# A change to a kernel

A Trainium2 kernel in Tile. Each change is traced through the code before it is run; then its result is given, and at the end why.

## The inputs

From the reference program:

~~~python
D_MODEL = 1024
BATCH = 1
SEQ = 2048
DEPTH = 1
GRID_W = 64
CTX_LEN = 256
D_MIX = D_MODEL
EPS = 1e-6
A_GROUPS = 4
A_WIDTH = D_MIX // 2
A_GROUP_DIM = A_WIDTH // A_GROUPS
CHUNK_A = 128
ROWS_PER_CHUNK = CHUNK_A // GRID_W
B_HEADS = 4
B_WIDTH = D_MIX - A_WIDTH
B_DV = B_WIDTH // B_HEADS
B_DK = B_DV // 2
B_KEY_WIDTH = B_HEADS * B_DK
GATE_RANK = 16
GATE_TAU = 16.0
CHUNK_B = 64
N_GROUPS = 8
EXPERTS_PER_GROUP = 8
N_EXPERTS = N_GROUPS * EXPERTS_PER_GROUP
TOP_K = 2
D_EXPERT = D_MODEL // 2
MOE_BLOCK = 128
OFF_AU = 0
OFF_AV = OFF_AU + A_WIDTH
OFF_BQ = OFF_AV + A_WIDTH
OFF_BR = OFF_BQ + B_KEY_WIDTH
OFF_BK = OFF_BR + B_WIDTH
OFF_BV = OFF_BK + B_KEY_WIDTH
OFF_BG = OFF_BV + B_WIDTH
D_IN = OFF_BG + 2 * GATE_RANK
kernel_name = 'hymba_gmlp_gla_hmoe_dit'
_drawn_inputs = setup_inputs
def setup_inputs(seed: int = 0) -> dict:
    key = jax.random.key(seed)
    ks = jax.random.split(key, 32)
    L, D = DEPTH, D_MODEL
    nrm = lambda k, shape, s: jax.random.normal(k, shape, jnp.float32) * s
    return {
        'x': nrm(ks[0], (BATCH, SEQ, D), 1.0),
        'c': nrm(ks[1], (BATCH, D), 1.0),
        'ctx': nrm(ks[2], (BATCH, CTX_LEN, D), 1.0),
        'c_ctx': nrm(ks[3], (D,), 1.0),
        'w_mod': nrm(ks[4], (L, D, 6 * D), 0.5 * D ** -0.5),
        'b_mod': nrm(ks[5], (L, 6 * D), 0.01),
        'g_norm1': 1.0 + nrm(ks[6], (L, D), 0.01),
        'w_in': nrm(ks[7], (L, D, D_IN), D ** -0.5),
        'ln_v_g': 1.0 + nrm(ks[8], (L, A_WIDTH), 0.01),
        'ln_v_b': nrm(ks[9], (L, A_WIDTH), 0.01),
        'w_sp': nrm(ks[10], (L, A_GROUPS, CHUNK_A, CHUNK_A), CHUNK_A ** -0.5),
        'b_sp': 1.0 + nrm(ks[11], (L, A_GROUPS, CHUNK_A), 0.01),
        'w_gate_up': nrm(ks[12], (L, 2, GATE_RANK, B_KEY_WIDTH), GATE_RANK ** -0.5),
        'b_gate': nrm(ks[13], (L, 2, B_KEY_WIDTH), 0.01),
        'g_gla': 1.0 + nrm(ks[14], (L, B_WIDTH), 0.01),
        'w_out': nrm(ks[15], (L, D_MIX, D), D_MIX ** -0.5),
        'g_norm2': 1.0 + nrm(ks[16], (L, D), 0.01),
        'w_router_g': nrm(ks[17], (L, D, N_GROUPS), D ** -0.5),
        'b_router_g': nrm(ks[18], (L, N_GROUPS), 0.01),
        'w_router_e': nrm(ks[19], (L, D, N_EXPERTS), D ** -0.5),
        'b_router_e': nrm(ks[20], (L, N_EXPERTS), 0.01),
        'w1': nrm(ks[21], (L, N_EXPERTS, D, D_EXPERT), D ** -0.5),
        'w3': nrm(ks[22], (L, N_EXPERTS, D, D_EXPERT), D ** -0.5),
        'w2': nrm(ks[23], (L, N_EXPERTS, D_EXPERT, D), D_EXPERT ** -0.5),
        'g_final': 1.0 + nrm(ks[24], (D,), 0.01),
    }
def setup_inputs(seed=0):
    import zlib
    import numpy as np
    out = dict(_drawn_inputs(seed))
    spreads = {}
    factors = {'ctx': 6.405,
     'c_ctx': 8.0,
     'b_mod': 4.192,
     'g_norm1': 8.0,
     'ln_v_g': 8.0,
     'ln_v_b': 8.0,
     'b_sp': 8.0,
     'b_gate': 8.0,
     'g_gla': 8.0,
     'g_norm2': 8.0,
     'b_router_g': 8.0,
     'b_router_e': 25.258,
     'g_final': 31.505}
    for name, (base, spread) in spreads.items():
        noise = np.random.default_rng([zlib.crc32(name.encode()), seed]).standard_normal(out[name].shape)
        drawn = base * np.exp(spread * noise) if base else spread * noise
        out[name] = __import__('jax').numpy.asarray(drawn.astype(out[name].dtype))
    for name, factor in factors.items():
        out[name] = (out[name] * factor).astype(out[name].dtype)
    return out
~~~

## The kernel

This version passes the check below. Parts that the changes do not touch are left out, as marked.

~~~python
from contextlib import ExitStack
import concourse.bass as bass
import concourse.tile as tile
from concourse import mybir
from concourse._compat import with_exitstack
F32 = mybir.dt.float32
F32R = mybir.dt.float32r
BF = mybir.dt.bfloat16
I32 = mybir.dt.int32
U32 = mybir.dt.uint32
AF = mybir.ActivationFunctionType
OP = mybir.AluOpType
AX = mybir.AxisListType
P = 128
S, D, LC = 2048, 1024, 256
KD = D // P
NT, NCT = S // P, LC // P
NP, NCP = NT // 2, NCT // 2
H, DK, DV, CB = 4, 64, 128, 64
G, NE, EG, F = 8, 64, 8, 512
KF = F // P
EPS = 1e-6
RS_C = 2.0 ** -65.56
@with_exitstack
def kernel_body(ctx: ExitStack, tc: tile.TileContext, a: dict, out: bass.AP):
    nc = tc.nc
    vec, act, pool, pe, sp = nc.vector, nc.scalar, nc.gpsimd, nc.tensor, nc.sync
    ctx.enter_context(tc.manual_schedule())
    const = ctx.enter_context(tc.tile_pool(name="const", bufs=1))
    dram = ctx.enter_context(tc.tile_pool(name="dram", bufs=1, space=bass.MemoryType.DRAM))
    ps1 = ExitStack()
    psp = ps1.enter_context(tc.tile_pool(name="ps", bufs=1, space=bass.MemoryType.PSUM))
    wa = ctx.enter_context(tc.tile_pool(name="wa", bufs=14))
    wb = ctx.enter_context(tc.tile_pool(name="wb", bufs=16))
    p1s = ExitStack()
    p1k = p1s.enter_context(tc.tile_pool(name="p1k", bufs=1))
    p1x = p1s.enter_context(tc.tile_pool(name="p1x", bufs=4))
    NB = {"tp": 2, "mm": 4, "aux": 2}
    def pt(tag, shape, name):
        return psp.tile(list(shape), F32, name=name, tag=tag, bufs=NB[tag])
    def dt(name, shape):
        return dram.tile(list(shape), F32, name=name)
# ... lines 43 to 49 left out
    bcD = dt("bcD", [4, D])
    tabD = dt("tabD", [NE * S, 2])
    def rsqrt(sm, dst, src, scale, n):
        x = sm.tile([P, n], F32, name="rs_x", tag=f"rs_x{n}", bufs=2)
        t = sm.tile([P, n], F32, name="rs_t", tag=f"rs_t{n}", bufs=2)
        vec.tensor_scalar(x, src, scale, EPS, op0=OP.mult, op1=OP.add)
        vec.tensor_scalar(t.bitcast(I32), x.bitcast(I32), 1, 0x7FFFFFFF,
                          op0=OP.logical_shift_right, op1=OP.bitwise_xor)
        vec.tensor_scalar(dst, t, RS_C, None, op0=OP.mult)
        for _ in range(3):
            vec.scalar_tensor_tensor(t, dst, -0.5, dst, op0=OP.mult, op1=OP.mult)
            vec.tensor_tensor(t, t, x, op=OP.mult)
            vec.scalar_tensor_tensor(dst, t, 1.5, dst, op0=OP.add, op1=OP.mult)
    def split_w(raw, hi, lo):
        act.activation(hi, raw, AF.Copy)
        vec.tensor_tensor(lo, raw, hi.bitcast(F32), op=OP.subtract)
    def mm3(o, lh, ll, wh, wl, start, stop):
        pe.matmul(o, lh, wh, start=start, stop=False)
        pe.matmul(o, lh, wl, start=False, stop=False)
        pe.matmul(o, ll, wh, start=False, stop=stop)
    def wraw(stg, src, n, per, cols, tag="x", bufs=2):
        out_ = []
        for k0 in range(0, n, per):
            m = min(per, n - k0)
            raw = stg.tile([P, m, cols], F32, name="raw", tag=tag, bufs=bufs)
            sp.dma_start(out=raw, in_=src[:, k0:k0 + m])
            out_.append(raw)
        return out_
    def wsplit1(raw, wp, hs, ls):
        m, cols = raw.shape[1], raw.shape[2]
        hi = wp.tile([P, m, cols], F32R, name="hi", tag="w")
        lo = wp.tile([P, m, cols], F32R, name="lo", tag="w")
        split_w(raw, hi, lo)
        hs += [hi[:, i] for i in range(m)]
        ls += [lo[:, i] for i in range(m)]
    def cload(name, shape, src=None, dt=F32, p=const):
        t = p.tile(list(shape), dt, name=name)
        sp.dma_start(out=t, in_=a[name] if src is None else src)
        return t
    es = ExitStack()
    wk = es.enter_context(tc.tile_pool(name="p1a", bufs=1))
    XT = {}
    def xload(pr):
        isc = pr < 0
        XT[pr] = []
        for t in range(2):
            x = wk.tile([P, D], F32, name="x", tag="x", bufs=2)
            r0 = (2 * (pr + NCP if isc else pr) + t) * P
            sp.dma_start(out=x, in_=(a["ctx"] if isc else a["x"])[r0:r0 + P])
            XT[pr].append(x)
    cs = cload("cs", [P, KD, 2])
    sig = const.tile([P, KD, 2], F32, name="sig")
    act.activation(sig, cs, AF.Silu)
    aT = const.tile([P, KD, 2], F32, name="aT")
    shT = const.tile([P, KD, 2], F32, name="shT")
    mrow = wa.tile([2, 2, 512], F32, name="mrow0", tag="w"), wa.tile([2, 2, 512], F32, name="mrow1", tag="w")
    bmod = wa.tile([2, D], F32, name="bmod0", tag="w"), wa.tile([2, D], F32, name="bmod1", tag="w")
    mtile = [wb.tile([P, D], F32, name="wt", tag="w") for _ in range(2 * KD)]
# ... lines 108 to 110 left out
        sp.dma_start(out=mtile[i], in_=a["w_modA"][i // KD, i % KD])
# ... lines 112 to 115 left out
    sp.dma_start(out=bmod[1], in_=a["b_mod"][:, D:2 * D].to_broadcast([2, D]))
    g1T = cload("g1T", [P, KD], p=p1k)
    cst = cload("cst", [P, 7 * P])
    ident, tri_f, tri_b, str_f, str_b, low, ones = (cst[:, i * P:(i + 1) * P] for i in range(7))
    raw_v = wraw(wb, a["w_v"], KD, 2, 512, "w", 16)
    trs = wk.tile([P, 4, P], F32R, name="trs")
# ... lines 122 to 124 left out
    wuw = wk.tile([98, H, 2, DK], F32, name="wuw", tag="la")
# ... lines 126 to 130 left out
        sp.dma_start(out=wuw[96:98, :, d, :],
                     in_=a["b_gate"][d:d + 1].rearrange("r (h k) -> r h k", h=H).to_broadcast([2, H, DK]))
    wuw = wuw.rearrange("r h d k -> r (h d k)")
    wup = wk.tile([98, 512], F32R, name="wup")
    wuh = wk.tile([98, 512], F32R, name="wuh", tag="lah")
    isb = wk.tile([98, 2], F32, name="isb")
# ... lines 137 to 140 left out
    dec = p1k.tile([P, 2 * (NT + NCT), H], F32, name="dec")
    qh, ql, rh, rl = [], [], [], []
    kgh, kgl, vh, vl, uh, ul, ah, al = ([] for _ in range(8))
    zgT = [wk.tile([98, P], F32R, name=f"zgT{i}") for i in range(2)]
    for z in zgT:
        vec.memset(z[96:98].bitcast(F32), 1.0)
    sf = [wk.tile([64, 512], F32, name=f"sf{i}") for i in range(2)]
    vec.memset(sf[0], 0.0)
    tt = wk.tile([P, 4, P], F32, name="tt")
    wsp = wk.tile([P, 4, P], F32, name="wsp")
    lng = wk.tile([P, 4], F32, name="lng")
    nsf = 0
    SSQ = {}
    def xsq(pr):
        ss = SSQ[pr] = wk.tile([P, 2], F32, name="ss", tag="ss")
        for t in range(2):
            sq = wk.tile([P, D], BF, name="sq", tag="ke")
            act.activation(sq, XT[pr][t], AF.Square, accum_out=ss[:, t:t + 1])
    def xnorm(pr):
        rs = wk.tile([P, 2], F32, name="rs", tag="rs")
        rsqrt(wk, rs, SSQ[pr], 1.0 / D, 2)
        for t in range(2):
            vec.tensor_scalar(XT[pr][t], XT[pr][t], rs[:, t:t + 1], None, op0=OP.mult)
    XH, XL = {}, {}
    def xhl_new(pr, g):
        for X, n in ((XH, "xh"), (XL, "xl")):
            if g == 0:
                X[pr] = []
            X[pr].append(p1x.tile([P, 2, 256], F32R, name=n, tag=n))
        return XH[pr][-1], XL[pr][-1]
    def xtr(pr, g):
# ... lines 172 to 178 left out
        xf = wk.tile([P, 2, 256], F32, name="xf", tag="xf", bufs=2)
# ... lines 180 to 187 left out
    LHL = {}
    KG, PV, KZ, VV, LA, PB, PR, KDt, KE = ({} for _ in range(9))
    def lhs(pr, t, k):
        ts = slice(t * P, (t + 1) * P)
        return XH[pr][k // 2][:, k % 2, ts], XL[pr][k // 2][:, k % 2, ts]
    def kv_mm(pr, t, k0, k1):
        ti = 2 * pr + t
# ... lines 195 to 201 left out
        if k1 == KD:
            kz = KZ[ti] = wk.tile([P, 352], F32, name="kz", tag="kz", bufs=2)
            act.activation(kz[:, 0:288], KG[ti], AF.Copy)
            zh = wk.tile([P, 32], F32R, name="zh", tag="zh")
# ... lines 206 to 208 left out
            VV[ti] = wk.tile([P, 512], F32, name="vv", tag="vv", bufs=2)
# ... lines 210 to 212 left out
    def zg_t(ti):
        pz = pt("tp", [96, P], "pz")
        pe.transpose(pz, KZ[ti][:, 256:352], ident)
        vec.tensor_copy(zgT[ti % 2][0:96], pz)
    def lg_mm(ti):
        lg = pt("aux", [P, 512], "lg")
        pe.matmul(lg, zgT[ti % 2], wup, start=True, stop=True)
        LA[ti] = wk.tile([P, 512], F32, name="la", tag="la")
        e1 = wk.tile([P, 512], F32, name="e1", tag="e1")
        act.activation(e1, lg, AF.Abs)
        act.activation(e1, e1, AF.Exp, scale=-1.0)
        act.activation(e1, e1, AF.Ln, bias=1.0)
        vec.scalar_tensor_tensor(LA[ti], lg, 0.0, e1, op0=OP.min, op1=OP.subtract)
        LHL[ti] = [wk.tile([P, 512], F32R, name=n, tag=n) for n in ("lah", "lal")]
        split_w(LA[ti], *LHL[ti])
    def pb_mm(ti):
# ... lines 229 to 232 left out
        def sums(ps, tri):
            for d in range(2):
                for i in range(2):
                    pe.matmul(ps[:, d], tri[d], lav[i][:, d], start=i == 0, stop=i == 1)
# ... lines 237 to 245 left out
        if not isc:
            en = wk.tile([P, 2, H, DK], F32, name="en", tag="e1")
            act.activation(en, pb, AF.Exp, scale=-1.0)
            KE[ti] = wk.tile([P, H, 2, DK], F32, name="ke", tag="ke")
            for d in range(2):
                vec.tensor_tensor(KE[ti][:, :, d], kk, en[:, d], op=OP.mult)
        er = wk.tile([P, 2, H, DK], F32, name="er", tag="er")
        act.activation(er, pr_, AF.Exp)
        KDt[ti] = wk.tile([P, H, 2, DK], F32, name="kd", tag="kd")
        for d in range(2):
            vec.tensor_tensor(KDt[ti][:, :, d], kk, er[:, d], op=OP.mult)
        if not isc:
            eb = wk.tile([P, 512], F32, name="eb", tag="lal")
# ... lines 259 to 261 left out
    def pk_tr(ti):
        pk = pt("tp", [P, 512], "pk")
        for h in range(H):
            pe.transpose(pk[:, h * P:(h + 1) * P], KE[ti][:, h].rearrange("p d k -> p (d k)"), ident)
        kt = wk.tile([P, 512], F32, name="kt", tag="er")
        vec.tensor_copy(kt, pk)
        pool.dma_start(out=kveD[ti, :, 0:512], in_=kt)
    def pkv_mm(ti):
        nonlocal nsf
        ci = 2 * (ti + NCT)
        for c in range(2):
# ... lines 273 to 282 left out
            kb = wk.tile([P, 512], F32, name="kb", tag="kb", bufs=2)
# ... lines 284 to 289 left out
    sc = [p1k.tile([P, 512], F32, name=f"sc{i}") for i in range(2)]
    pool.memset(sc[0][64:128], 0.0)
    nsb = 0
    def back(ci, tag="kbb"):
        nonlocal nsb
        s0, s1 = sc[nsb % len(sc)], sc[(nsb + 1) % len(sc)]
        nsb += 1
        kb = wk.tile([P, 512], F32, name="kbb", tag=tag, bufs=2)
        sp.dma_start(out=kb[64:128], in_=kvbD[ci])
        for h in range(H):
            hs = slice(h * P, (h + 1) * P)
            pool.tensor_scalar(s1[64:128, hs], s0[64:128, hs], dec[64:128, ci, h:h + 1], None, op0=OP.mult)
        pool.tensor_tensor(s1[64:128], s1[64:128], kb[64:128], op=OP.add)
    T = NT - 1
    PU, PAV, GU, GA = {}, {}, {}, {}
    def u_mm(pr, cp, i):
        if i == 0:
            PU[pr, cp] = pt("mm", [P, 2, 256], "pu")
        cs_ = slice((2 * cp + i) * P, (2 * cp + i + 1) * P)
        for k in range(KD):
            mm3(PU[pr, cp][:, i], uh[k][:, cs_], ul[k][:, cs_], XH[pr][k // 2][:, k % 2], XL[pr][k // 2][:, k % 2],
                k == 0, k == KD - 1)
    def u_gelu(pr, cp):
        GU[cp] = wk.tile([P, 2, 256], F32, name="gu", tag="gu", bufs=2)
        act.activation(GU[cp], PU[pr, cp], AF.Gelu_apprx_tanh)
    def av_mm(pr, t, k0, k1):
        if k0 == 0:
            PAV[t] = pt("mm", [P, 512], "pav")
        for k in range(k0, k1):
            lh, ll = lhs(pr, t, k)
            mm3(PAV[t], lh, ll, ah[k], al[k], k == 0, k == KD - 1)
    def av_ln(t):
        ga = GA[t] = wk.tile([P, 4, P], F32, name="ga", tag="ga", bufs=2)
        act.activation(ga, PAV[t], AF.Gelu_apprx_tanh)
        st = wk.tile([P, 4, 6], F32, name="st", tag="st")
        mv = wk.tile([P, 4, 2], F32, name="mv", tag="mv")
# ... lines 326 to 329 left out
        rs = wk.tile([P, 4], F32, name="rs4", tag="rs4")
# ... lines 331 to 333 left out
    def psx_mm(pr, t):
        ti, ga = 2 * pr + t, GA[t]
# ... lines 336 to 339 left out
        if ti < T:
            mf = wk.tile([P, 4, P], F32, name="mf", tag="mf")
        else:
            mf = wb.tile([P, 4, P], F32, name="mf", tag="w")
# ... lines 344 to 380 left out
    def ua_load(i):
        src, k = (a["w_u"], i) if i < KD else (a["w_av"], i - KD)
        raw = wk.tile([P, 512], F32, name="raw", tag="gu" if i % 4 < 2 else "ga", bufs=2)
        sp.dma_start(out=raw, in_=src[:, k])
        raw_ua.append(raw)
    def ua_split(i):
        hs, ls = (uh, ul) if i < 4 else (ah, al)
        hi = wb.tile([P, 2, 512], F32R, name="hi", tag="w")
        lo = wb.tile([P, 2, 512], F32R, name="lo", tag="w")
        for j in range(2):
            split_w(raw_ua[2 * i + j], hi[:, j], lo[:, j])
            hs.append(hi[:, j])
            ls.append(lo[:, j])
    lnb = wk.tile([P, 512], F32, name="lnb", tag="er")
    bsp = wk.tile([1, 512], F32, name="bsp", tag="mf")
    sp.dma_start(out=wsp, in_=a["w_spT"])
    sp.dma_start(out=lng, in_=a["lngT"])
    sp.dma_start(out=lnb, in_=a["ln_v_b"].to_broadcast([P, 512]))
    sp.dma_start(out=bsp, in_=a["b_sp"])
# ... lines 400 to 498 left out
    QP, RP, KVE, SS = {}, {}, {}, {T: [None, None]}
    def c_s0(ti, c):
        SS[ti][c] = sc[nsb % len(sc)]
        sp.dma_start(out=SS[ti][c][0:64], in_=sD[2 * ti + c])
    def c_kv(ti):
        if ti == T:
            KVE[ti] = [wb.tile([P, 512], F32, name=f"kve{i}", tag="w") for i in range(3)]
        else:
            KVE[ti] = [wk.tile([P, 512], F32, name=f"kve{i}", tag=f"kve{i}", bufs=2) for i in range(3)]
        for i in (2, 0, 1):
            sp.dma_start(out=KVE[ti][i], in_=kveD[ti, :, i * 512:(i + 1) * 512])
    def q_mm(ti):
        QP[ti] = pt("mm", [P, 256], "pq")
        for k in range(KD):
            mm3(QP[ti], *lhs(ti // 2, ti % 2, k), qh[k], ql[k], k == 0, k == KD - 1)
    def r_mm(ti, k0, k1):
        if k0 == 0:
            RP[ti] = pt("mm", [P, 512], "prr")
        for k in range(k0, k1):
            mm3(RP[ti], *lhs(ti // 2, ti % 2, k), rh[k], rl[k], k == 0, k == KD - 1)
# ... lines 519 to 533 left out
    W, WT = {}, []
    NW, NR = 25, 28
    def wload(n):
        for m in range(len(W), min(n, len(seq))):
            if m < NR:
                WT.append((wa if m < 14 else wb if m < NW else wk).tile([P, D], F32, name=f"we{m}", tag="w" if m < NW else f"we{m}"))
            e, k = seq[m]
            W[e, k] = WT[m % NR]
            sp.dma_start(out=W[e, k], in_=a["w_e"][e, :, k * D:(k + 1) * D])
    es = ExitStack()
    wk = es.enter_context(tc.tile_pool(name="p1c", bufs=1))
    atf = wk.tile([P, H, P], F32, name="atf")
    atb = wk.tile([P, H, P], F32, name="atb")
    pool.memset(atf, 0.0)
    pool.memset(atb, 0.0)
    sc += [wk.tile([P, 512], F32, name=f"sc{i}") for i in range(2, 5)]
    nsb = 1
    back(2 * (T + NCT))
    QE, QT, AT, SR, PO, BO, XF = ({} for _ in range(7))
    def c_x(pr):
        XF[pr] = []
        for i in range(2):
            xf = wk.tile([P, 4, 256], F32, name="xfc", tag="x", bufs=2)
            sp.dma_start(out=xf, in_=xD[pr, :, 4 * i:4 * i + 4])
            XF[pr].append(xf)
    def c_split(pr, g):
        split_w(XF[pr][g // 2][:, 2 * (g % 2):2 * (g % 2) + 2], *xhl_new(pr, g))
    def c_st(ti):
        SS[ti] = [None, None]
        for c in (1, 0):
            c_s0(ti, c)
            if 2 * ti + c:
                back(2 * (ti + NCT) + c)
    def c_q(ti):
        pq = QP[ti]
        qe = QE[ti] = wk.tile([P, H, 2, DK], F32, name="qe", tag="qe")
        ebv = KVE[ti][2].rearrange("p (d h k) -> p d h k", d=2, h=H)
        for d in range(2):
            vec.scalar_tensor_tensor(qe[:, :, d], pq.rearrange("p (h k) -> p h k", h=H), DK ** -0.5, ebv[:, d],
                                     op0=OP.mult, op1=OP.mult)
    def c_r(ti):
        SR[ti] = wk.tile([P, 512], F32, name="sr", tag="sr", bufs=2)
        act.activation(SR[ti], RP[ti], AF.Silu)
    def c_qt(ti):
        pqt = pt("tp", [P, H, P], "pqt")
        for h in range(H):
            pe.transpose(pqt[:, h], QE[ti][:, h].rearrange("p d k -> p (d k)"), ident)
        QT[ti] = wk.tile([P, H, P], F32, name="qt", tag="qt", bufs=2)
        act.activation(QT[ti], pqt, AF.Copy)
    def c_att(ti):
# ... lines 584 to 593 left out
        AT[ti] = wk.tile([P, H, P], F32, name="at", tag="at")
        vec.tensor_tensor(AT[ti], atf, atb, op=OP.add)
    def c_o(ti):
# ... lines 597 to 604 left out
        ss = wk.tile([P, H], F32, name="ss4", tag="ss4")
        jk = wk.tile([P, H, P], BF, name="jk", tag="jk")
        for h in range(H):
            act.activation(jk[:, h], po[:, h], AF.Square, accum_out=ss[:, h:h + 1])
        rs = wk.tile([P, H], F32, name="rs4c", tag="rs4c")
        rsqrt(wk, rs, ss, 1.0 / DV, H)
        bo = BO[ti] = wk.tile([P, H, P], F32, name="bo", tag="bo")
# ... lines 612 to 614 left out
    def c_bt(ti):
        pbt = pt("tp", [P, H, P], "pbt")
        for h in range(H):
            pe.transpose(pbt[:, h], BO[ti][:, h], ident)
        if ti:
            mf = wk.tile([P, H, P], F32, name="mfc", tag="mfc")
        else:
            mf = wa.tile([P, H, P], F32, name="mfc", tag="w")
        for h in range(H):
            act.activation(mf[:, h], pbt[:, h], AF.Copy, scale=ggl[:, h:h + 1])
        act.dma_start(out=mxD[ti, :, 4:8], in_=mf)
    MW, RO = {}, {}
    def mod2_load(i, pl=wb):
        for k in range(2 * i, 2 * i + 2):
            wt = MW[k // KD, k % KD] = pl.tile([P, D], F32, name="wt2", tag="w")
            sp.dma_start(out=wt, in_=a["w_modB"][k // KD, k % KD])
    macc = None
    g1b = wk.tile([P, D], F32, name="g1b")
    def mod2(i):
        nonlocal macc
        grp, k0 = i // 4, (i % 4) * 2
        if k0 == 0:
            macc = wk.tile([P, D], F32, name="macc", tag="macc") if grp < 3 else wa.tile([P, D], F32, name="macc", tag="w")
            vec.memset(macc, 0.0)
            sp.dma_start(out=macc[0:1], in_=a["b_mod"][:, (2 + grp) * D:(3 + grp) * D])
        for k in range(k0, k0 + 2):
            wt = MW.pop((grp, k))
            vec.scalar_tensor_tensor(macc, wt, sig[:, k, 0:1], macc, op0=OP.mult, op1=OP.add)
    def mod2_mm(i):
        grp, k0 = i // 4, (i % 4) * 2
        if k0 == 6:
            bct = g1b if grp == 0 else wa.tile([P, D], F32, name="bct", tag="w")
            if grp == 2:
                gn2 = wb.tile([P, D], F32, name="gn2", tag="w")
                sp.dma_start(out=gn2, in_=a["g_norm2"].to_broadcast([P, D]))
            for j in range(2):
                c = slice(j * 512, (j + 1) * 512)
                pm = pt("mm", [P, 512], "pm2")
                pe.matmul(pm, ones, macc[:, c], start=True, stop=True)
                if grp == 2:
                    vec.scalar_tensor_tensor(bct[:, c], pm, 1.0, gn2[:, c], op0=OP.add, op1=OP.mult)
                else:
                    vec.tensor_copy(bct[:, c], pm)
            if grp:
                pool.dma_start(out=bcD[grp:grp + 1], in_=bct[0:1])
    oh_, ol_ = [], []
    def wo_load(k):
        RO[k] = wa.tile([P, D], F32, name="rawo", tag="w")
        sp.dma_start(out=RO[k], in_=a["w_o"][:, k])
        pool.tensor_tensor(RO[k], RO[k], g1b, op=OP.mult)
    def wo(k):
        raw = RO.pop(k)
        hi = wb.tile([P, D], F32R, name="hi", tag="w")
        lo = wb.tile([P, D], F32R, name="lo", tag="w")
        split_w(raw, hi, lo)
        oh_.append(hi)
        ol_.append(lo)
    MX, MF, XR, PM = {}, [], {}, {}
    def d_x(ti, pl=None, tag="xd"):
        x = XR[ti] = (pl or wk).tile([P, D], F32, name="xd", tag=tag, **({} if pl else {"bufs": 2}))
        sp.dma_start(out=x, in_=a["x"][ti * P:(ti + 1) * P])
    def d_mm(ti, j, k0=0, k1=KD):
        mh, ml = MX[ti]
        c = slice(j * 512, (j + 1) * 512)
        if k0 == 0:
            PM[ti, j] = pt("mm", [P, 512], "pmx")
        pm = PM[ti, j]
        for k in range(k0, k1):
            mm3(pm, mh[:, k], ml[:, k], oh_[k][:, c], ol_[k][:, c], k == 0, k == KD - 1)
    NQ = 12
# ... lines 685 to 694 left out
    for it in range(NT):
        ti = T - it
# ... lines 697 to 734 left out
        if it == NT - 3:
            for i in range(2):
                mf = wk.tile([P, KD, P], F32, name="mfd", tag="x", bufs=2)
                sp.dma_start(out=mf, in_=mxD[T - i])
                MF.append(mf)
        if it == NT - 2:
            for i in range(2):
                MX[T - i] = [wa.tile([P, KD, P], F32R, name=f"mx{j}", tag="w") for j in range(2)]
# ... lines 743 to 749 left out
    coh = const.tile([P, NE], F32, name="coh")
    vec.memset(coh, 0.0)
    es = ExitStack()
    wk = es.enter_context(tc.tile_pool(name="p1d", bufs=1))
    bc = [wk.tile([P, D], F32, name=f"bc{i}") for i in range(2)]
    wr = wk.tile([P, KD, G + NE], F32, name="wr")
    br = wk.tile([P, G + NE], F32, name="br")
    iota = wk.tile([P, NE], F32, name="iota")
    HH, HN, HT = ({} for _ in range(3))
    def d_load(ti):
        mf = wk.tile([P, KD, P], F32, name="mfd", tag="x", bufs=2)
        sp.dma_start(out=mf, in_=mxD[ti])
        mh = wk.tile([P, KD, P], F32R, name="mhd", tag="mhd", bufs=2)
        ml = wk.tile([P, KD, P], F32R, name="mld", tag="mld", bufs=2)
        act.activation(mh, mf, AF.Copy)
        pool.tensor_tensor(ml, mf, mh.bitcast(F32), op=OP.subtract)
        MX[ti] = mh, ml
    for i in range(2):
        sp.dma_start(out=bc[i], in_=bcD[1 + i:2 + i].to_broadcast([P, D]))
    sh2b, a2b = bc
    pos = wk.tile([P, 2 * P], F32, name="pos")
    pool.iota(pos, pattern=[[1, 2 * P]], base=0, channel_multiplier=0, allow_small_or_imprecise_dtypes=True)
    tok1 = wk.tile([P, NT], F32, name="tok1")
    pool.iota(tok1, pattern=[[P, NT]], base=1, channel_multiplier=1, allow_small_or_imprecise_dtypes=True)
    off = wk.tile([P, 1], F32, name="off")
    vec.tensor_scalar(off, tok1[:, 0:1], float(S), None, op0=OP.add)
    sp.dma_start(out=wr, in_=a["w_r72"])
    sh2T = wk.tile([P, KD], F32, name="sh2T")
    br2 = wk.tile([P, G + NE], F32, name="br2")
    sp.dma_start(out=iota, in_=a["iota"])
    sp.dma_start(out=br, in_=a["b_r72"].to_broadcast([P, G + NE]))
    ti_f = wk.tile([P, 512, 2], F32, name="ti_f", tag="ht")
# ... lines 782 to 787 left out
    tok = wk.tile([P, NT], F32, name="tok")
    pool.iota(tok, pattern=[[P, NT]], base=0, channel_multiplier=1, allow_small_or_imprecise_dtypes=True)
    def d_mix(ti, j):
        if j == 0:
            HH[ti] = wk.tile([P, D], F32, name="hd", tag="hd", bufs=2)
        c = slice(j * 512, (j + 1) * 512)
        if (ti, j) not in PM:
            d_mm(ti, j)
        vec.tensor_tensor(HH[ti][:, c], PM[ti, j], XR[ti][:, c], op=OP.add)
    def d_norm(ti):
        h = HH[ti]
        pool.dma_start(out=accD[ti * P:(ti + 1) * P], in_=h)
        ss = wk.tile([P, 1], F32, name="ssd", tag="ssd")
        hn = HN[ti] = wk.tile([P, D], F32, name="hn", tag="hn")
# ... lines 802 to 806 left out
        rs = wk.tile([P, 1], F32, name="rsd", tag="rsd")
        rsqrt(wk, rs, ss, 1.0 / D, 1)
        vec.scalar_tensor_tensor(hn, h, rs, a2b, op0=OP.mult, op1=OP.mult)
        pool.tensor_tensor(hn, hn, sh2b, op=OP.add)
        pool.dma_start(out=hnD[ti * P:(ti + 1) * P], in_=hn)
    def d_norm0(ss):
        rs = wk.tile([P, 1], F32, name="rsd", tag="rsd")
        rsqrt(wk, rs, ss, 1.0 / D, 1)
        act.activation(XR[0], HN[0], AF.Copy, scale=rs)
        pool.tensor_tensor(XR[0], XR[0], sh2b, op=OP.add)
        pool.dma_start(out=hnD[0:P], in_=XR[0])
        return rs
    def d_tr(ti):
        ht = HT[ti] = wk.tile([P, KD, P], F32, name="ht", tag="ht")
        for q in range(2):
            tp = pt("tp", [P, 4, P], "tpd")
            for i in range(4):
                c = 4 * q + i
                pe.transpose(tp[:, i], HN[ti][:, c * P:(c + 1) * P], ident)
            act.activation(ht[:, 4 * q:4 * q + 4], tp, AF.Copy)
    RT = {}
    sm = lambda n, w=1, dt=F32: wk.tile([P, w], dt, name=n, tag=n)
    PL = {}
    def d_logit(ti):
        pl = PL[ti] = pt("aux", [P, G + NE], "pl")
        for k in range(KD):
            pe.matmul(pl, HT[ti][:, k], wr[:, k], start=k == 0, stop=k == KD - 1)
    def d_route(ti, rs=None):
        L = wk.tile([P, G + NE], F32, name="L", tag="L")
        if rs is None:
            vec.tensor_tensor(L, PL[ti], br, op=OP.add)
        else:
            vec.scalar_tensor_tensor(L, PL[ti], rs, br2, op0=OP.mult, op1=OP.add)
        gm, gi, gif = sm("gm", 8), sm("gi", 8, U32), sm("gif")
        vec.max(gm, L[:, 0:8])
        vec.max_index(gi, gm, L[:, 0:8])
        vec.tensor_copy(gif, gi[:, 0:1])
        nm, se, eg = sm("nm"), sm("se"), sm("eg", 8)
        og, mk = sm("og", 8), wk.tile([P, G, EG], F32, name="mk", tag="mk")
        vec.tensor_scalar(og, iota[:, 0:8], gif, None, op0=OP.is_equal)
        vec.tensor_scalar(nm, gm[:, 0:1], -1.0, None, op0=OP.mult)
        act.activation(eg, L[:, 0:8], AF.Exp, bias=nm, accum_out=se)
        vec.tensor_tensor(mk, L[:, 8:72].rearrange("p (g e) -> p g e", g=G),
                          og[:, :, None].to_broadcast([P, G, EG]), op=OP.mult)
        le = sm("le", 8)
        vec.tensor_reduce(le, mk.rearrange("p g e -> p e g"), axis=AX.X, op=OP.add)
        m1, i1, f = sm("m1", 8), sm("i1", 8, U32), sm("f", 2)
        vec.max(m1, le)
        vec.max_index(i1, m1, le)
        vec.tensor_copy(f[:, 0:1], i1[:, 0:1])
        o1, le2 = sm("o1", 8), sm("le2", 8)
        vec.tensor_scalar(o1, iota[:, 0:8], f[:, 0:1], None, op0=OP.is_equal)
        vec.scalar_tensor_tensor(le2, o1, -3.0e38, le, op0=OP.mult, op1=OP.add)
        m2, i2 = sm("m2", 8), sm("i2", 8, U32)
        vec.max(m2, le2)
        vec.max_index(i2, m2, le2)
        vec.tensor_copy(f[:, 1:2], i2[:, 0:1])
        df, e2, ef = sm("df"), sm("e2"), sm("ef", 2)
        vec.tensor_tensor(df, m2[:, 0:1], m1[:, 0:1], op=OP.subtract)
        act.activation(e2, df, AF.Exp)
        vec.scalar_tensor_tensor(ef, gif.to_broadcast([P, 2]), 8.0, f, op0=OP.mult, op1=OP.add)
        oh = wk.tile([P, 2, NE], F32, name="oh", tag="oh")
        vec.tensor_tensor(oh, iota[:, None, :].to_broadcast([P, 2, NE]), ef[:, :, None].to_broadcast([P, 2, NE]),
                          op=OP.is_equal)
        ot = wk.tile([P, NE], F32, name="ot", tag="ot")
        vec.tensor_tensor(ot, oh[:, 0], oh[:, 1], op=OP.add)
        RT[ti] = e2, se, ot, oh, ef
    def d_rank(ti):
        e2, se, ot, oh, ef = RT[ti]
        dn = sm("dn")
        prk = pt("aux", [P, NE], "prk")
        pe.matmul(prk, low, ot, start=True, stop=False)
        pe.matmul(prk, ones, coh, start=False, stop=True)
        pair = const.tile([P, 2, 2], F32, name="pair", tag="pair", bufs=3)
        pool.tensor_copy(pair[:, :, 0], tok[:, ti:ti + 1].to_broadcast([P, 2]))
        what = wk.tile([P, 2, 2, NE], F32, name="what", tag="what")
        act.activation(what[:, :, 0], oh, AF.Copy, scale=tok1[:, ti:ti + 1])
        vec.scalar_tensor_tensor(dn, e2, 1.0, se, op0=OP.add, op1=OP.mult)
        vec.reciprocal(pair[:, 0, 1:2], dn)
        vec.tensor_tensor(pair[:, 1, 1:2], pair[:, 0, 1:2], e2, op=OP.mult)
        for i in range(2):
            act.activation(what[:, i, 1], oh[:, i], AF.Copy, scale=pair[:, i, 1:2])
        rk, at = sm("rk", 2), wk.tile([P, 2, 2 * P], F32, name="at", tag="at")
        ri = const.tile([P, 2], I32, name="ri", tag="ri", bufs=3)
        prod = wk.tile([P, 2, NE], F32, name="prod", tag="prod")
        vec.tensor_tensor(prod, oh, prk[:, None, :].to_broadcast([P, 2, NE]), op=OP.mult)
        vec.tensor_tensor(coh, coh, ot, op=OP.add)
        vec.tensor_reduce(rk, prod, axis=AX.X, op=OP.add)
        for i in range(2):
            vec.tensor_scalar(at[:, i], pos, rk[:, i:i + 1], None, op0=OP.is_equal)
        vec.scalar_tensor_tensor(ri, ef, float(S), rk, op0=OP.mult, op1=OP.add)
        SC[ti], TB[ti] = (ri, pair), (at, what)
    def d_tab(ti):
        at, what = TB[ti]
        for i in range(2):
            for b in range(2):
                pe.matmul(slots[:, b].rearrange("p i e -> p (i e)"), at[:, i, b * P:(b + 1) * P],
                          what[:, i].rearrange("p i e -> p (i e)"), start=False,
                          stop=ti == 0 and i == 1 and b == 1, skip_group_check=True)
    def d_scat(ti):
        ri, pair = SC[ti]
        for i in range(2):
            pool.indirect_dma_start(out=tabD, out_offset=bass.IndirectOffsetOnAxis(ap=ri[:, i:i + 1], axis=0),
                                    in_=pair[:, i], in_offset=None)
    SC, TB = {}, {}
    TRK = 5
    for it in range(NT):
        ti = T - it
# ... lines 915 to 923 left out
        if 4 <= it < 11:
            wload(2 * (it - 3))
        d_mix(ti, 0)
        if it >= 3:
            d_rank(ti + 3)
            d_scat(ti + 3)
        if it >= 2:
            d_logit(ti + 2)
            d_route(ti + 2)
        if ti == 0:
            d_mm(0, 1, 0, 4)
            d_tr(1)
            d_tab(3)
            d_rank(2)
            d_scat(2)
            d_mm(0, 1, 4, KD)
            d_logit(1)
        d_mix(ti, 1)
        if it >= 3 and ti:
            d_tab(ti + 3)
        if it and ti:
            d_tr(ti + 1)
        ss = d_norm(ti)
        if it == 0:
            d_load(T - 2)
            sp.dma_start(out=sh2T, in_=bcD[1:2].rearrange("o (k p) -> p (o k)", p=P))
        if it == 2:
            HT[-1] = wa.tile([P, KD, P], F32, name="ht", tag="w")
            pool.tensor_copy(HT[-1], sh2T[:, :, None].to_broadcast([P, KD, P]))
        if it == 3:
            d_logit(-1)
# ... lines 955 to 957 left out
        if it == 4:
            mod2_mm(NQ + 3)
    d_tab(2)
    d_tr(0)
    d_route(1)
    d_logit(0)
    rs0 = d_norm0(ss)
    d_rank(1)
    d_tab(1)
    d_route(0, rs0)
    d_rank(0)
    d_tab(0)
    xgr = [wb.tile([P, D], F32R, name=f"xg{i}", tag="w") for i in range(3)]
    xqr = [wb.tile([P, D], F32R, name="xq0", tag="w")]
    for x in xgr + xqr:
        pool.memset(x.bitcast(F32), 0.0)
    y2 = wb.tile([P, D], F32, name="y2", tag="w")
    wload(NW)
    NB2 = 2 * NE
    idx = const.tile([P, NB2], I32, name="idx")
    gate = const.tile([P, NB2], F32, name="gate")
    none = wk.tile([P, 2, NE], F32, name="none")
# ... lines 980 to 983 left out
    nblk = const.tile([1, NE], I32, name="nblk")
    which = const.tile([1, NE + 1], I32, name="which")
    ps1.close()
    es = ExitStack()
    psp = es.enter_context(tc.tile_pool(name="pse", bufs=2, space=bass.MemoryType.PSUM))
    wk = es.enter_context(tc.tile_pool(name="moe", bufs=1))
    g2b = wk.tile([P, D], F32, name="g2b")
    col = lambda t, e: t[:, e:e + 1]
    def gath(x, ix):
        pool.indirect_dma_start(out=x, out_offset=None, in_=hnD,
                                in_offset=bass.IndirectOffsetOnAxis(ap=ix, axis=0),
                                bounds_check=S - 1, oob_is_err=False)
    xqr.append(wk.tile([P, D], F32R, name="xq1"))
    xg, xq = ([x.bitcast(F32) for x in xs] for xs in (xgr, xqr))
    for e in range(3):
        gath(xg[e], col(idx, e))
    pool.memset(xq[1], 0.0)
    d_scat(1)
    d_scat(0)
    wload(NR)
    sp.dma_start(out=g2b, in_=bcD[3:4].to_broadcast([P, D]))
    pc = psp.tile([P, NE], F32, name="pc", tag="th")
    pe.matmul(pc, ones, coh, start=True, stop=True)
    ci_ = wk.tile([1, NE], I32, name="ci_")
    vec.tensor_scalar(ci_, pc[0:1], float(P - 1), None, op0=OP.add)
    vec.tensor_scalar(nblk, ci_, 7, None, op0=OP.logical_shift_right)
    mor = wk.tile([1, NE + 2], F32, name="mor", tag="sh2")
    pair = wk.tile([1, NE + 1], F32, name="pair", tag="she")
# ... lines 1012 to 1016 left out
    BOUND = "a count of at most S rows over blocks of P"
    xhl = [wk.tile([P, KD, P], F32R, name=n) for n in ("xhe", "xle")]
    def xprep(x, hl):
        xh, xl = hl
        tp = [psp.tile([P, 4, P], F32, name="tpe", tag="tpe") for _ in range(2)]
        for c in range(KD):
            pe.transpose(tp[c // 4][:, c % 4], x[:, c * P:(c + 1) * P], ident)
        for q in range(2):
            qs = slice(4 * q, 4 * q + 4)
            act.activation(xh[:, qs], tp[q], AF.Copy)
            vec.tensor_tensor(xl[:, qs], tp[q], xh[:, qs].bitcast(F32), op=OP.subtract)
        return hl
    def wsplit(raw, i, u, bufs):
        wh = wk.tile([P, 512], F32R, name="whe", tag="whe" + u, bufs=bufs)
        wl = wk.tile([P, 512], F32R, name="wle", tag="wle" + u, bufs=bufs)
        split_w(raw[:, i * 512:(i + 1) * 512], wh, wl)
        return wh, wl
    def splits(seq, n, split):
        pos = {v: i for i, v in enumerate(seq)}
        done, m = {}, 0
        def get(*v, n=n):
            nonlocal m
            if n == 0:
                return done[v]
            while m < min(pos[v] + n, len(seq)):
                done[seq[m]] = split(*seq[m])
                m += 1
            return done.pop(v) if n > 1 else None
        get.split = lambda: m // 2
        get.drop = done.pop
        return get
    LA, LX, LH, MID = 6, 3, 4, 2
    half = lambda l: [(e, k, i) for e, k in l for i in range(2)]
    ahead = splits(half(seq), LA, lambda e, k, i: wsplit(W[e, k], i, "", LA))
    def again(e, k0, k1):
        return splits(half([(e, k) for k in range(k0, k1)]), LX, lambda e, k, i: wsplit(W[e, k], i, "2", LX))
    def reload(e, k, i):
        wh = wk.tile([P, 512], F32R, name="whe", tag="whe2", bufs=LX)
        wl = wk.tile([P, 512], F32R, name="wle", tag="wle2", bufs=LX)
        raw = y2[:, F:]
        pool.dma_start(out=raw, in_=a["w_e"][e, :, k * D + i * 512:k * D + (i + 1) * 512])
        split_w(raw, wh, wl)
        return wh, wl
    def mm1(e, xx, ws=ahead, th=None):
        xh, xl = xx
        pa = [psp.tile([P, F], F32, name="pa", tag="pa") for _ in range(2)]
        for k in range(KD):
            if k == 2 and th is not None:
                hsplit(th, hx)
            for i in range(2):
                mm3(pa[i], xh[:, k], xl[:, k], *ws(e, k, i), k == 0, k == KD - 1)
        return pa
    def glu(pa, sh=None):
        if sh is None:
            sh = wk.tile([P, F], F32, name="she", tag="she")
        act.activation(sh, pa[0], AF.Silu)
        vec.tensor_tensor(sh, sh, pa[1], op=OP.mult)
        return sh
    hx = [wk.tile([P, KF, P], F32R, name=n) for n in ("hhe", "hle")]
    def hprep(sh, hx, tag="pa"):
        th = psp.tile([P, KF, P], F32, name="th", tag=tag)
        for i in range(KF):
            pe.transpose(th[:, i], sh[:, i * P:(i + 1) * P], ident)
        if hx is not None:
            hsplit(th, hx)
        return th
    def hsplit(th, hx):
        hh, hl = hx
        act.activation(hh, th, AF.Copy)
        vec.tensor_tensor(hl, th, hh.bitcast(F32), op=OP.subtract)
    def mm2(e, hx, py, k0, k1, ws=ahead):
        hh, hl = hx
        for k in range(k0, k1):
            for i in range(2):
                mm3(py[i], hh[:, k], hl[:, k], *ws(e, KD + k, i), k == 0, k == KF - 1)
    def pyt(tag="py"):
        return [psp.tile([P, 512], F32, name="py", tag=tag) for _ in range(2)]
    def yevac(py, gt, y=None):
        if y is None:
            y = wk.tile([P, D], F32, name="ye", tag="ye")
        for i in range(2):
            act.activation(y[:, i * 512:(i + 1) * 512], py[i], AF.Copy, scale=gt)
        pool.tensor_tensor(y, y, g2b, op=OP.mult)
        return y
    def scat(y, ix):
        pool.indirect_dma_start(out=accD, out_offset=bass.IndirectOffsetOnAxis(ap=ix, axis=0),
                                in_=y, in_offset=None, bounds_check=S - 1, oob_is_err=False,
                                compute_op=OP.add)
    sh2 = wk.tile([P, F], F32, name="sh2", tag="sh2")
    hx2 = [wk.tile([P, KF, P], F32R, name=n) for n in ("hh2", "hl2")]
    def more(e):
        n = nc.values_load(nblk[0:1, e:e + 1], engines=[mybir.EngineType.Pool], min_val=0, max_val=S // P,
                           skip_runtime_bounds_check_because=BOUND)
        with tc.If(n > 1, preferred_fallthrough_block=False):
            gath(xq[e % 2], col(idx, NE + e))
    def extra1(e, x, ws, sh, mid=None):
        xh, xl = (t.rearrange("p (k n) -> p k n", k=KD) for t in (xgr[e % 3], xqr[e % 2]))
        tp = [psp.tile([P, 4, P], F32, name="tpx", tag="pa") for _ in range(2)]
# ... lines 1115 to 1125 left out
    def extra2(e, ws, ix, gt):
        py = pyt("pa")
        mm2(e, hx2, py, 0, KF, ws)
        scat(yevac(py, gt, y2), ix)
    def count(t, e, m):
        return nc.values_load(t[0:1, e:e + 1], min_val=0, max_val=m, skip_runtime_bounds_check_because=BOUND)
    def extras(e, w, mid=lambda: None):
        x = xq[(e + 1) % 2]
        with tc.If(w > 0, preferred_fallthrough_block=False) as some:
# ... lines 1135 to 1137 left out
            if e + 1 < NE:
                with tc.If(w < 3, preferred_fallthrough_block=True) as first:
                    extra1(e + 1, x, again(e + 1, 0, KD), sh2, mid)
                    n = count(nblk, e + 1, S // P)
                    with tc.If(n > 2, preferred_fallthrough_block=False):
                        with tc.For_i(2, n, 1) as i:
                            tb2 = wk.tile([P, 2], F32, name="tb2")
                            pool.dma_start(out=tb2, in_=tabD[bass.ds(i * P + (e + 1) * S, P)])
                            ix2 = wk.tile([P, 1], I32, name="ix2")
                            pool.tensor_copy(ix2, tb2[:, 0:1])
                            gath(x, ix2)
                            rl2 = lambda *v, n=0: None if n else reload(*v)
                            extra1(e + 1, x, rl2, y2[:, 0:F])
                            extra2(e + 1, rl2, ix2, tb2[:, 1:2])
                        hprep(sh2, hx2)
# ... lines 1153 to 1160 left out
    ahead(0, 2, 1, n=1)
    sh = glu(mm1(0, xprep(xg[0], xhl)))
    xx = xprep(xg[1], xhl)
    th = hprep(sh, None, "th")
    extras(-1, count(which, 0, 3))
    done = KD
    wload(min(done, ahead.split()) + NR)
    gath(xg[0], col(idx, 3))
    more(2)
    for e in range(NE):
# ... lines 1171 to 1174 left out
        py = pyt()
        w = count(which, e + 1, 3)
        mm2(e, hx, py, 0, 1, lambda e, k, i: ahead(e, k, i, n=LH - i))
        extras(e, w, lambda: mm2(e, hx, py, 1, MID, lambda *v: ahead(*v, n=0)))
        for k in range(1, MID):
# ... lines 1180 to 1198 left out
    with tc.tile_pool(name="fin", bufs=1) as wk:
        gf = wk.tile([P, D], F32, name="gf")
        hf = [wk.tile([P, D], F32, name=f"hf{i}") for i in range(NT)]
        for h, ti in zip(hf, range(NT)):
# ... lines 1203 to 1205 left out
        for g in range(0, NT, 2):
            ss = wk.tile([P, 2], F32, name="ssf", tag="ssf", bufs=2)
            for i in range(2):
                sq = wk.tile([P, D], BF, name="sqf", tag="sqf")
                act.activation(sq, hf[g + i], AF.Square, accum_out=ss[:, i:i + 1])
            rs = wk.tile([P, 2], F32, name="rsf", tag="rsf", bufs=2)
# ... lines 1212 to 1216 left out
def _layout(inp):
    import numpy as np
    A = {k: np.asarray(v) for k, v in inp.items()}
# ... lines 1220 to 1248 left out
    same = j // CB == i // CB
# ... lines 1250 to 1255 left out
    z["iota"] = np.tile(np.arange(NE, dtype=np.float32), (P, 1))
    return {k: np.ascontiguousarray(v) for k, v in z.items()}
def kernel(**inputs):
# ... lines 1259 to 1265 left out
    for name, v in z.items():
        arrays[f"in_{name}_dram"] = v
        aps[name] = nc.dram_tensor(f"in_{name}_dram", v.shape, mybir.dt.from_np(v.dtype), kind="ExternalInput").ap()
    out = nc.dram_tensor("out_0_dram", (S, D), F32, kind="ExternalOutput").ap()
# ... lines 1270 to 1274 left out
~~~

## The check

Each version is built for the chip and then run in the instruction-level simulator with its race detector on. The run must end, and the outputs must be finite and agree with the reference within bounds. A version can fail by a data race, a semaphore race, a deadlock, NaN or inf, wrong values, a read of memory that it has not written, or a refusal by the build. The simulator fills memory that was never written with NaN and refuses most reads of bytes that still belong to an earlier tile. Tile gives a tile its slot at its first write; tiles of one tag take their slots in the order in which the code first writes them, while other ready work may be reordered; a deadlock over slots is found when the kernel is built. The race detector takes semaphore waits and drains, with what follows from them, as order. Queue order serves between TensorE's matmuls and transposes, except in the row-tile case below; on another engine it does not order a compute instruction's write after an earlier compute instruction's read, whatever the distance. It also counts as data races, when nothing orders them, two engines on one PSUM bank and 32-partition quadrant, reads included; two matmuls from different row tiles of one tiling mode into one bank and quadrant; and two Pool instructions in which different Q7 cores both read or both write the same 16 partitions, the cores being counted from each operand's start partition. A wait on an engine's compute instruction covers its earlier compute instructions. Most reads of SBUF or PSUM bytes last written under another tensor's name are refused, padding included.

## Change 1, to the kernel above

~~~diff
--- before.py
+++ after.py
@@ -1,4 +1,5 @@
 from contextlib import ExitStack
+from itertools import zip_longest
 import concourse.bass as bass
 import concourse.tile as tile
 from concourse import mybir
@@ -533,13 +534,13 @@
         seq += [(e, KD + k) for k in range(KF)]
     W, WT = {}, []
     NW, NR = 25, 28
-    def wload(n):
+    def wload(n, eng=sp):
         for m in range(len(W), min(n, len(seq))):
             if m < NR:
                 WT.append((wa if m < 14 else wb if m < NW else wk).tile([P, D], F32, name=f"we{m}", tag="w" if m < NW else f"we{m}"))
             e, k = seq[m]
             W[e, k] = WT[m % NR]
-            sp.dma_start(out=W[e, k], in_=a["w_e"][e, :, k * D:(k + 1) * D])
+            eng.dma_start(out=W[e, k], in_=a["w_e"][e, :, k * D:(k + 1) * D])
     es = ExitStack()
     wk = es.enter_context(tc.tile_pool(name="p1c", bufs=1))
     atf = wk.tile([P, H, P], F32, name="atf")
@@ -825,77 +826,115 @@
                 pe.transpose(tp[:, i], HN[ti][:, c * P:(c + 1) * P], ident)
             act.activation(ht[:, 4 * q:4 * q + 4], tp, AF.Copy)
     RT = {}
-    sm = lambda n, w=1, dt=F32: wk.tile([P, w], dt, name=n, tag=n)
+    sm = lambda n, w=1, dt=F32: wk.tile([P, w], dt, name=n, tag=n, bufs=2)
     PL = {}
     def d_logit(ti):
         pl = PL[ti] = pt("aux", [P, G + NE], "pl")
         for k in range(KD):
             pe.matmul(pl, HT[ti][:, k], wr[:, k], start=k == 0, stop=k == KD - 1)
-    def d_route(ti, rs=None):
-        L = wk.tile([P, G + NE], F32, name="L", tag="L")
+    def g_route(ti, rs=None):
+        L = wk.tile([P, G + NE], F32, name="L", tag="L", bufs=2)
         if rs is None:
             vec.tensor_tensor(L, PL[ti], br, op=OP.add)
+            yield
         else:
             vec.scalar_tensor_tensor(L, PL[ti], rs, br2, op0=OP.mult, op1=OP.add)
+            yield
         gm, gi, gif = sm("gm", 8), sm("gi", 8, U32), sm("gif")
         vec.max(gm, L[:, 0:8])
+        yield
         vec.max_index(gi, gm, L[:, 0:8])
+        yield
         vec.tensor_copy(gif, gi[:, 0:1])
+        yield
         nm, se, eg = sm("nm"), sm("se"), sm("eg", 8)
-        og, mk = sm("og", 8), wk.tile([P, G, EG], F32, name="mk", tag="mk")
+        og, mk = sm("og", 8), wk.tile([P, G, EG], F32, name="mk", tag="mk", bufs=2)
         vec.tensor_scalar(og, iota[:, 0:8], gif, None, op0=OP.is_equal)
+        yield
         vec.tensor_scalar(nm, gm[:, 0:1], -1.0, None, op0=OP.mult)
+        yield
         act.activation(eg, L[:, 0:8], AF.Exp, bias=nm, accum_out=se)
         vec.tensor_tensor(mk, L[:, 8:72].rearrange("p (g e) -> p g e", g=G),
                           og[:, :, None].to_broadcast([P, G, EG]), op=OP.mult)
+        yield
         le = sm("le", 8)
         vec.tensor_reduce(le, mk.rearrange("p g e -> p e g"), axis=AX.X, op=OP.add)
+        yield
         m1, i1, f = sm("m1", 8), sm("i1", 8, U32), sm("f", 2)
         vec.max(m1, le)
+        yield
         vec.max_index(i1, m1, le)
+        yield
         vec.tensor_copy(f[:, 0:1], i1[:, 0:1])
+        yield
         o1, le2 = sm("o1", 8), sm("le2", 8)
         vec.tensor_scalar(o1, iota[:, 0:8], f[:, 0:1], None, op0=OP.is_equal)
+        yield
         vec.scalar_tensor_tensor(le2, o1, -3.0e38, le, op0=OP.mult, op1=OP.add)
+        yield
         m2, i2 = sm("m2", 8), sm("i2", 8, U32)
         vec.max(m2, le2)
+        yield
         vec.max_index(i2, m2, le2)
+        yield
         vec.tensor_copy(f[:, 1:2], i2[:, 0:1])
+        yield
         df, e2, ef = sm("df"), sm("e2"), sm("ef", 2)
         vec.tensor_tensor(df, m2[:, 0:1], m1[:, 0:1], op=OP.subtract)
+        yield
         act.activation(e2, df, AF.Exp)
         vec.scalar_tensor_tensor(ef, gif.to_broadcast([P, 2]), 8.0, f, op0=OP.mult, op1=OP.add)
-        oh = wk.tile([P, 2, NE], F32, name="oh", tag="oh")
+        yield
+        oh = wk.tile([P, 2, NE], F32, name="oh", tag="oh", bufs=2)
         vec.tensor_tensor(oh, iota[:, None, :].to_broadcast([P, 2, NE]), ef[:, :, None].to_broadcast([P, 2, NE]),
                           op=OP.is_equal)
-        ot = wk.tile([P, NE], F32, name="ot", tag="ot")
+        yield
+        ot = wk.tile([P, NE], F32, name="ot", tag="ot", bufs=2)
         vec.tensor_tensor(ot, oh[:, 0], oh[:, 1], op=OP.add)
+        yield
         RT[ti] = e2, se, ot, oh, ef
-    def d_rank(ti):
+    def g_rank(ti, *more_):
         e2, se, ot, oh, ef = RT[ti]
         dn = sm("dn")
         prk = pt("aux", [P, NE], "prk")
         pe.matmul(prk, low, ot, start=True, stop=False)
+        for m in more_:
+            pe.matmul(prk, ones, m, start=False, stop=False)
         pe.matmul(prk, ones, coh, start=False, stop=True)
         pair = const.tile([P, 2, 2], F32, name="pair", tag="pair", bufs=3)
         pool.tensor_copy(pair[:, :, 0], tok[:, ti:ti + 1].to_broadcast([P, 2]))
-        what = wk.tile([P, 2, 2, NE], F32, name="what", tag="what")
+        what = wk.tile([P, 2, 2, NE], F32, name="what", tag="what", bufs=2)
         act.activation(what[:, :, 0], oh, AF.Copy, scale=tok1[:, ti:ti + 1])
         vec.scalar_tensor_tensor(dn, e2, 1.0, se, op0=OP.add, op1=OP.mult)
+        yield
         vec.reciprocal(pair[:, 0, 1:2], dn)
+        yield
         vec.tensor_tensor(pair[:, 1, 1:2], pair[:, 0, 1:2], e2, op=OP.mult)
+        yield
         for i in range(2):
             act.activation(what[:, i, 1], oh[:, i], AF.Copy, scale=pair[:, i, 1:2])
-        rk, at = sm("rk", 2), wk.tile([P, 2, 2 * P], F32, name="at", tag="at")
+        rk, at = sm("rk", 2), wk.tile([P, 2, 2 * P], F32, name="at", tag="at", bufs=2)
         ri = const.tile([P, 2], I32, name="ri", tag="ri", bufs=3)
-        prod = wk.tile([P, 2, NE], F32, name="prod", tag="prod")
+        prod = wk.tile([P, 2, NE], F32, name="prod", tag="prod", bufs=2)
         vec.tensor_tensor(prod, oh, prk[:, None, :].to_broadcast([P, 2, NE]), op=OP.mult)
+        yield
         vec.tensor_tensor(coh, coh, ot, op=OP.add)
+        yield
         vec.tensor_reduce(rk, prod, axis=AX.X, op=OP.add)
+        yield
         for i in range(2):
             vec.tensor_scalar(at[:, i], pos, rk[:, i:i + 1], None, op0=OP.is_equal)
+            yield
         vec.scalar_tensor_tensor(ri, ef, float(S), rk, op0=OP.mult, op1=OP.add)
+        yield
         SC[ti], TB[ti] = (ri, pair), (at, what)
+    def lanes(*gs):
+        for _ in zip_longest(*gs):
+            pass
+    def d_route(ti):
+        lanes(g_route(ti))
+    def d_rank(ti):
+        lanes(g_rank(ti))
     def d_tab(ti):
         at, what = TB[ti]
         for i in range(2):
@@ -935,7 +974,6 @@
             d_tr(1)
             d_tab(3)
             d_rank(2)
-            d_scat(2)
             d_mm(0, 1, 4, KD)
             d_logit(1)
         d_mix(ti, 1)
@@ -958,20 +996,18 @@
         if it == 4:
             mod2_mm(NQ + 3)
     d_tab(2)
+    xgr = [wb.tile([P, D], F32R, name=f"xg{i}", tag="w") for i in range(3)]
+    xqr = [wb.tile([P, D], F32R, name="xq0", tag="w")]
+    y2 = wb.tile([P, D], F32, name="y2", tag="w")
     d_tr(0)
-    d_route(1)
     d_logit(0)
     rs0 = d_norm0(ss)
-    d_rank(1)
-    d_tab(1)
-    d_route(0, rs0)
-    d_rank(0)
-    d_tab(0)
-    xgr = [wb.tile([P, D], F32R, name=f"xg{i}", tag="w") for i in range(3)]
-    xqr = [wb.tile([P, D], F32R, name="xq0", tag="w")]
     for x in xgr + xqr:
         pool.memset(x.bitcast(F32), 0.0)
-    y2 = wb.tile([P, D], F32, name="y2", tag="w")
+    lanes(g_route(1), g_route(0, rs0))
+    lanes(g_rank(1), g_rank(0, RT[1][2]))
+    d_tab(1)
+    d_tab(0)
     wload(NW)
     NB2 = 2 * NE
     idx = const.tile([P, NB2], I32, name="idx")
@@ -998,10 +1034,10 @@
     for e in range(3):
         gath(xg[e], col(idx, e))
     pool.memset(xq[1], 0.0)
-    d_scat(1)
-    d_scat(0)
-    wload(NR)
-    sp.dma_start(out=g2b, in_=bcD[3:4].to_broadcast([P, D]))
+    wload(NR, pool)
+    pool.dma_start(out=g2b, in_=bcD[3:4].to_broadcast([P, D]))
+    for ti in (2, 1, 0):
+        d_scat(ti)
     pc = psp.tile([P, NE], F32, name="pc", tag="th")
     pe.matmul(pc, ones, coh, start=True, stop=True)
     ci_ = wk.tile([1, NE], I32, name="ci_")
@@ -1045,7 +1081,7 @@
         get.split = lambda: m // 2
         get.drop = done.pop
         return get
-    LA, LX, LH, MID = 6, 3, 4, 2
+    LA, LX, LH, MID = 5, 4, 4, 2
     half = lambda l: [(e, k, i) for e, k in l for i in range(2)]
     ahead = splits(half(seq), LA, lambda e, k, i: wsplit(W[e, k], i, "", LA))
     def again(e, k0, k1):
@@ -1158,7 +1194,7 @@
             mid()
     for e in range(2):
         more(e)
-    ahead(0, 2, 1, n=1)
+    ahead(0, 2, 0, n=1)
     sh = glu(mm1(0, xprep(xg[0], xhl)))
     xx = xprep(xg[1], xhl)
     th = hprep(sh, None, "th")
~~~

### Trace

1. Hunks in order.
- Import of `zip_longest`.
- `wload` gains `eng`; touches the DMA into `W[e, k]` (tags "w", we25 to we27).
- `sm`, L, mk, oh, ot, what, at, prod go to `bufs=2` in p1d; route and rank become generators; `more_` adds a matmul into `prk` (PSUM tag "aux", 2 bufs); `lanes` interleaves.
- `d_scat(2)` leaves the `ti == 0` branch (tags "pair", "ri", 3 bufs, const).
- xgr, xqr, y2 are declared earlier (wb, tag "w"); the memsets move up; tiles 1 and 0 are routed and ranked interleaved.
- `wload(NR, pool)` and the g2b load move to the Pool queue; scatters 2, 1, 0 follow.
- LA 6 to 5, LX 3 to 4 (tags whe, wle, whe2, wle2).
- Priming becomes `ahead(0, 2, 0, n=1)`.

2. Can "aux" hold the new order? Sequence: `PL[1]` (in the loop), `d_logit(0)` writes `PL[0]`: both slots are taken. `g_route(1)` trip 1 reads `PL[1]` into L; `g_route(0, rs0)` trip 1 reads `PL[0]`. Both reads precede the first `prk` write. `prk` of tile 1 and `prk` of tile 0 then take the two freed slots. `g_route(0)` needs `rs0`, written by `d_norm0` before the lanes, and tag "rsd" is not reallocated between. No cycle.

3. Do the interleaved generators fit two slots per tag? Tiles still alive from tile 2: `e2, se, ot, oh, ef` are read in `d_rank(2)`, inside the loop. `at, what` of tile 2 are read by `d_tab(2)`, written before the lanes; those of tile 3 by `d_tab(3)`. So each tag has at most tiles 1 and 0 alive. `ot` of tile 1 is read by both ranks, and tile 0's `ot` has the other slot. `what` and `at` of 1 and 0 stay alive until `d_tab(1)`, `d_tab(0)`: two tiles, two slots.

4. Are the ranks right? `coh` holds tiles 15 to 2 when the lanes start. Trip 1: `g_rank(1)` issues `low·ot1 + ones·coh`; `g_rank(0)` issues `low·ot0 + ones·ot1 + ones·coh`. Both `coh` reads are traced in trip 1. The updates `vec.tensor_tensor(coh, coh, ot, op=OP.add)` come in trip 5, tile 1 then tile 0, so Tile sees write-after-read against both matmuls. Tile 0's rank gets ot1 once through `more_` and not through `coh`, which equals the old serial sum. The group in `prk` has `start=True` first, `stop=True` last, shapes [128,128] by [128,64] in fp32, each `prk` in its own bank. The final `pc` reads `coh` after both adds.

5. Do three bufs of "pair" and "ri" suffice with the scatter of tile 2 delayed? `d_scat(3)` runs at it = 15 before `d_rank(2)`. Alive until the final loop: tiles 2, 1, 0, three tiles in three slots. Tile 1's pair takes the slot of tile 4, tile 0's that of tile 3, both scattered earlier. The later `pair` with `tag="she"` lives in another pool. The pool is `const`, so the tiles outlive `ps1.close()`.

6. Is tabD written in time? Its printed reader is `tabD[bass.ds(...)]` in `extras`, after the scatters. The initial fill near `ti_f` is in left-out lines 782 to 787, earlier than all scatters. Scatter indices `ef*S + rk` stay unique by step 4. The three scatters write the same DRAM tile, which Tile tracks as write-after-write; consecutive scatters already take that form with `for i in range(2)`.

7. Does the wb order matter? A slot is given at first write. The order of first writes is memsets of xgr and xq0, then `wload(NW)` tiles, then y2, as before; only the memsets move ahead of the routing. At that point wb holds 16 split w_out tiles (8 hi, 8 lo), last read by `d_mm(0, 1, 4, KD)` in the loop. The loop's `wload(2 * (it - 3))` reaches 14 at it = 10, all in wa. The memsets wait only on matmuls traced earlier, which need nothing from later Pool work. Count afterwards: 4 + 11 (m = 14 to 24) + y2 = 16 slots. Each memset covers partitions 0 to 127 of a different tile, so the cores match its Pool neighbours (`pool.tensor_tensor(XR[0], ...)`, `pool.tensor_copy(pair...)`), and no tile is shared.

8. Are the Pool-queue DMAs legal? we25 to we27 are fp32 to fp32, [128,1024], plain copies. The g2b load broadcasts its source; the Trainium skill, "DMA: Bandwidth & Descriptors", states that a source may repeat and that plain DMAs issue from GpSimd. `bcD[3]` is written by `mod2_mm(NQ + 3)` at it = 4, a tracked dependency on a DRAM tile. The destinations lie in moe, over space of earlier pools, with slot release handled by Tile.

9. Space. p1d grows per partition by at 2048, what 1024, oh 512, prod 512, L 288, mk 256, ot 256 bytes, plus about 18 small tiles at 32 bytes: near 5.5 KiB. wa and wb take 120 KiB; the visible p1d tiles sum to about 56 KiB (bc 8, mfd/mhd/mld 24, hd 8, hn 4, ht 4, xd 8 if allocated there is extra). The total cannot be formed, since lines 743 to 749 and the fate of p1k and p1x are left out. In moe, LA gives up 2 × 2 KiB and LX adds 2 × 2 KiB: no change.

10. Priming with LA = 5. If seq opens with (0,0), (0,1), (0,2), then `pos[(0,2,0)]` = 4, and n = 1 splits m = 0 to 4: five tiles in five slots, none popped. The old call had pos 5, six tiles, six slots. First use `get(0,0,0)` with n = 5 splits up to 5, nothing new. `get(0,0,1)` splits index 5 into the slot of index 0, whose `mm3` is already traced. Middle, pos p: indices p to p+4 alive, five. At the end `min(..., len(seq))` caps it.

11. The stretch around `extras`. Let p be the position of (e, KD, 0). `ahead(e, k, i, n=LH - i)` splits up to p+4 for i = 0 and p+1+3 = p+4 for i = 1. Inside the branch, n = 0 reads p+2 and p+3, both already split. Alive are p to p+3, four of five. The previous call with n = 5 at p−1 reaches p+4 exclusive at most, so no split lands beyond what the slots hold. Calls after the branch are in left-out lines 1180 to 1198; they go through `ahead`, whose default look-ahead equals its bufs.

12. `again` with LX = 4: look-ahead 4, bufs 4 in both `wsplit` and `reload`, so the tag is consistent. Each `again` covers one expert's range and is capped by its own length, so deeper look-ahead reads no weight outside that range. `wload(min(done, ahead.split()) + NR)`: a shorter look-ahead makes `split()` no larger, so ring tiles are overwritten no earlier than before. `extra1` and `extras` are partly left out.

13. Weighing. No fault follows from the printed lines. The riskiest new access is tile 0's read of `coh` against the interleaved update, closed by both matmuls being traced in trip 1, with `pe.matmul(prk, ones, m, start=False, stop=False)` supplying ot1. The remaining exposure is the 5.5 KiB growth of p1d, which would be a build refusal. The forecast is a pass.

Verdict before the run: it passes the check (chance of passing: 77 in 100).

### Result

The version passed the check.

## Why change 1 passed

A near version deadlocked:

~~~text
DeadlockException: Deadlock detected!
Tile whe_11304 (needed by I-11306, InstActivation from kernel.py::65) is waiting for a slot of tag 'whe' (without tag= or offset=, a tile's tag is its name) of pool 'moe' (bufs=5); all of that tag's slots are held by whe_11284, whe_11288, whe_11292, whe_11296, whe_11300.
If the tiles on a line above must be live at the same time, raise bufs= for their tag or give some of them another tag.
  line 1306, in kernel: with _tile.TileContext(nc) as tc:
~~~

From that version to this one:

~~~diff
--- before.py
+++ after.py
@@ -1082,5 +1082,5 @@
         get.drop = done.pop
         return get
-    LA, LX, LH, MID = 5, 3, 4, 2
+    LA, LX, LH, MID = 5, 4, 4, 2
     half = lambda l: [(e, k, i) for e, k in l for i in range(2)]
     ahead = splits(half(seq), LA, lambda e, k, i: wsplit(W[e, k], i, "", LA))
@@ -1195,5 +1195,5 @@
     for e in range(2):
         more(e)
-    ahead(0, 2, 1, n=1)
+    ahead(0, 2, 0, n=1)
     sh = glu(mm1(0, xprep(xg[0], xhl)))
     xx = xprep(xg[1], xhl)
~~~

The tightest place is tag "whe" in pool moe. `wsplit(W[e, k], i, "", LA)` gives it `bufs=LA`, and the change lowers LA from 6 to 5. The rule comes from the code and the message: tiles of a tag that must be live together cannot outnumber its slots.

The priming call splits while `m < pos[v] + n`, and with `n=1` it pops nothing. The last readers of those tiles are the `mm3` calls in `mm1(0, ...)`, traced after it. The order in `half(seq)` is likely (0,0,0), (0,0,1), (0,1,0), (0,1,1), (0,2,0), (0,2,1); the start of `seq` is not printed. The runs fix the two positions all the same: `half` puts (0,2,1) directly after (0,2,0), and priming to (0,2,1) overflowed five slots while priming to (0,2,0) did not. `ahead(0, 2, 0, n=1)` has position 4 and makes five pairs for five slots.

The near version kept `ahead(0, 2, 1, n=1)`, position 5, six pairs, with LA = 5. The message matches: whe_11284, whe_11288, whe_11292, whe_11296 and whe_11300 hold the slots of "bufs=5", and whe_11304 waits. It is needed by I-11306, the activation at line 65, which is `act.activation(hi, raw, AF.Copy)` in `split_w`. That write is traced ahead of the matmuls that free a slot. In the kernel before the change, the same call was protected by LA = 6. The other line that differs, LX from 3 to 4, sets the slots of tags whe2 and wle2, which the message does not name. The build found the deadlock, so no program existed. The pass is a simulator result and settles nothing about the chip.

The trace in hindsight. The forecast was right. Step 10 decided it: five primed tiles in five slots, against six for the old call. Step 13 ranked `coh` as riskiest and passed over this margin of zero.

In step 9 the list does not add up to "about 56 KiB": the listed items, 8 + 24 + 8 + 4 + 4, give 48 KiB. The printed p1d tiles that it leaves out (`wr`, `pos`, `at`, `what` and smaller ones) add about 10 KiB before the change, so the total itself is near the mark. The small `sm` tiles number 20 with `dn` and `rk`, not 18, which leaves the growth near 5.5 KiB.

Step 10 rested on the unprinted start of `seq`; the five holders and one waiter in the message fit it. Steps 6, 9, 11 and 12 rested partly on left-out lines. The pass settles the space doubt over p1d and the `ahead` calls after `extras`.

To carry over. When a look-ahead depth that also sets `bufs` of a tag is lowered, count the tiles that every priming or special-`n` call leaves live before their last reader is traced, and compare that count with the new number of slots.
